# A change to a kernel

A Trainium2 kernel in raw Bass. Each change is traced through the code before it is run; then its result is given, and at the end why.

## The inputs

From the reference program:

~~~python
D_MODEL = 1024
BATCH = 1
SEQ = 1024
DEPTH = 1
HG_HEADS = 4
HG_DK = 128
HG_DV = 128
HG_WIDTH = HG_HEADS * HG_DK
HG_CHUNK = 64
DA_HEADS = 4
DA_HEAD = 64
DA_VDIM = 2 * DA_HEAD
DA_QK_WIDTH = DA_HEADS * 2 * DA_HEAD
DA_WIDTH = DA_HEADS * DA_VDIM
Q_BLOCK = 128
ROPE_THETA = 10000.0
N_GROUPS = 4
EXPERTS_PER_GROUP = 8
N_EXPERTS = N_GROUPS * EXPERTS_PER_GROUP
TOP_K = 2
D_FF_EXPERT = 512
MOE_BLOCK = 128
EPS = 1e-6
IN_COLS = 4 * HG_WIDTH + 2 * DA_QK_WIDTH + DA_WIDTH + 2 * D_MODEL
HEAD_DIM = 64
MIX_WIDTH = D_MODEL
A_HEADS = (MIX_WIDTH // 2) // HEAD_DIM
A_KV_HEADS = 2
A_GROUP = A_HEADS // A_KV_HEADS
B_HEADS = (MIX_WIDTH // 2) // HEAD_DIM
WINDOW = 128
BLOCK = 128
D_FF = 4 * D_MODEL
A_Q_W = A_HEADS * HEAD_DIM
A_KV_W = A_KV_HEADS * HEAD_DIM
B_W = B_HEADS * HEAD_DIM
IN_SPLITS = tuple(np.cumsum([A_Q_W, A_KV_W, A_KV_W, B_W, B_W, B_W]).tolist())
IN_WIDTH = A_Q_W + 2 * A_KV_W + 3 * B_W + B_HEADS
_drawn_inputs = setup_inputs
def setup_inputs(seed=0):
    out = dict(first_inputs(seed))
    for name, value in second_inputs(seed + 1).items():
        if name != "x":
            out[name + "_2"] = value
    return out
def setup_inputs(seed=0):
    import zlib
    import numpy as np
    out = dict(_drawn_inputs(seed))
    spreads = {}
    factors = {'hg_out_norm': 3.116,
     'b_router_group': 3.491,
     'attn_norm_g_2': 5.658,
     'q_norm_a_2': 8.0,
     'k_norm_a_2': 8.0,
     'sink_logits_2': 193.978,
     'q_norm_b_2': 8.0,
     'k_norm_b_2': 8.0,
     'mlp_norm_g_2': 3.506}
    for name, (base, spread) in spreads.items():
        noise = np.random.default_rng([zlib.crc32(name.encode()), seed]).standard_normal(out[name].shape)
        drawn = base * np.exp(spread * noise) if base else spread * noise
        out[name] = __import__('jax').numpy.asarray(drawn.astype(out[name].dtype))
    for name, factor in factors.items():
        out[name] = (out[name] * factor).astype(out[name].dtype)
    return out
~~~

## The kernel

This version passes the check below. Parts that the changes do not touch are left out, as marked.

~~~python
from contextlib import ExitStack
import math
import numpy as np
import concourse.bass as bass
import concourse.mybir as mybir
from concourse.alu_op_type import AluOpType as ALU
ACT = mybir.ActivationFunctionType
AX = mybir.AxisListType
F32, F32R, BF16, I32 = mybir.dt.float32, mybir.dt.float32r, mybir.dt.bfloat16, mybir.dt.int32
P = 128
S, D = 1024, 1024
NT, ND = S // P, D // P
# ... lines 13 to 27 left out
HD, AH, AKV, BH = 64, 8, 2, 8
# ... lines 29 to 31 left out
RING = 4
# ... lines 33 to 53 left out
RINGS, CONST, ACTS, FREE, XRES = 0, 24, 32, 96, 175
class Env:
    def __init__(self, nc, ctx, dram):
# ... lines 57 to 61 left out
        self.bank = [self.pair[i // 2][:, i % 2 * N:i % 2 * N + N] for i in range(8)]
# ... lines 63 to 73 left out
        self.sems, self.kept_sems = [], []
    def sem(self, name):
        self.nsem += 1
        self.sems.append(self.nc.alloc_semaphore(name=f"{name}_{self.nsem}"))
        return self.sems[-1]
    def recycle_sems(self):
        self.nc.clear_and_free_semaphores([s for s in self.sems if s not in self.kept_sems])
        self.nc.all_engine_barrier()
        self.sems, self.kept_sems = self.kept_sems, []
def keep_clock(pe, v, bank, n):
    for _ in range(n):
        pe.matmul(v.bank[bank][:, 0:P], v.ident[:, :], v.ident[:, :], start=True, stop=True)
# ... lines 86 to 88 left out
class FirstColumns:
    BETWEEN = 3
    def __init__(self, v, w, cols, gain, raw_kb, hi_kb, lo_kb, gain_kb, small_kb, ready, free, link_name):
# ... lines 92 to 98 left out
        self.hi_done, self.lo_done = sem("first_hi_done"), sem("first_lo_done")
# ... lines 100 to 114 left out
    def low(self, dve, ks):
        for k in ks:
            dve.wait_ge(self.hi_done, k + 1)
            dve.tensor_tensor(self.lo[:, k, :], self.raw_of(k), self.hi[:, k, :].bitcast(F32), ALU.subtract).then_inc(self.lo_done, 1)
# ... lines 119 to 160 left out
    def multiply(self, pe, t):
# ... lines 162 to 166 left out
        for k in range(ND):
            if t == 0:
                pe.wait_ge(self.lo_done, k + 1)
# ... lines 170 to 175 left out
    def tensor(self, pe):
        keep_clock(pe, self.v, 7, self.SPARE[0])
        self.turn(pe, 0)
        keep_clock(pe, self.v, 7, self.SPARE[1])
        for t in range(NT):
            self.multiply(pe, t)
class FirstOfInput(FirstColumns):
    SPARE = (20, 10)
# ... lines 184 to 234 left out
class FirstOfBlock2(FirstColumns):
    SPARE = (38, 10)
# ... lines 237 to 301 left out
        self.after = None
        self.units = range(*rows_) if kind == "nat" else range(2 * (cols // P))
class Ring:
    def __init__(self, v, cols=N):
        self.v, self.cols = v, cols
        self.landed = [v.sem(f"w_landed{i}") for i in range(RING)]
        self.hi_done, self.lo_done = v.sem("w_hi_done"), v.sem("w_lo_done")
    def load_first(self, sp, tiles):
        for i in range(RING):
            (ap, c0, c1), = tiles[i].parts
# ... lines 312 to 317 left out
    def low_first(self, pool):
        for i in range(RING):
            pool.wait_ge(self.hi_done, i + 1)
            c = slice(0, self.cols)
            pool.tensor_tensor(self.v.w_lo[:, i, c], self.v.w_raw[:, i, c], self.v.w_hi[:, i, c].bitcast(F32), ALU.subtract).then_inc(self.lo_done, 1)
# ... lines 323 to 325 left out
class LastColumns:
    BETWEEN = 5
    def __init__(self, v, w, gain, act, raw_kb, hi_kb, lo_kb, gain_kb, junk_kb, xs_kb, start, free, freed, xs=4, junk_dt=F32):
# ... lines 329 to 338 left out
        self.hi_done, self.lo_done = sem("last_hi_done"), sem("last_lo_done")
        self.out_done, self.added, self.squared = sem("last_out"), sem("last_added"), sem("last_squared")
        self.ms_done, self.rt_done, self.xs_done, self.turned = sem("ms_done"), sem("rt_done"), sem("xs_done"), sem("turned")
    def load(self, sp):
        for s, count in self.start:
            sp.wait_ge(s, count)
# ... lines 345 to 352 left out
    def low(self, pool):
        for k in range(ND):
            pool.wait_ge(self.hi_done, k + 1)
            pool.tensor_tensor(self.lo[:, k, :], self.raw[:, k, :], self.hi[:, k, :].bitcast(F32), ALU.subtract).then_inc(self.lo_done, 1)
    def multiply(self, pe, t, between=None):
# ... lines 358 to 364 left out
        for k in range(ND):
            if t == 0:
                pe.wait_ge(self.lo_done, k + 1)
# ... lines 368 to 410 left out
class RouterColumns(LastColumns):
# ... lines 412 to 430 left out
            pe.wait_ge(self.xs_done, 2 * t + h + 1)
            if t < 2:
                pe.wait_ge(self.free, self.freed + b + 1)
            else:
                pe.wait_ge(read, 2 * (t - 2) + h + 1)
            for c in range(4):
                k = 4 * h + c
                mm = pe.transpose(self.v.bank[b][:, c * P:(c + 1) * P], self.slot(t)[:, k * P:(k + 1) * P], self.v.ident[:, :])
            mm.then_inc(self.turned, 1)
    def inverse(self, dve, then, t):
        c = slice(t, t + 1)
        dve.wait_ge(self.squared, t + 1)
        dve.tensor_scalar(self.ms[:, c], self.ss[:, c], 1.0 / D, EPS, ALU.mult, ALU.add).then_inc(self.ms_done, 1)
        dve.wait_ge(self.rt_done, t + 1)
        inverse_root(dve, then, self.r[:, c], self.ms[:, c], self.rt[:, c], self.tmp[:, c])
# ... lines 446 to 452 stand in the diff
    landed, hi_done, lo_done, used = ring.landed, ring.hi_done, ring.lo_done, sem("w_used")
    ready, free = sems
# ... lines 455 to 461 stand in the diff
                if i >= RING:
                    sp.wait_ge(lo_done, i - RING + 1)
                for ap, c0, c1 in turns[i][0].parts:
                    sp.dma_start(v.w_raw[:, i % RING, c0:c1], ap).then_inc(landed[i % RING], 16)
            if head:
                head.sync(sp)
            if prelude:
                prelude.sync(sp)
            if sp_before:
                sp_before(sp)
            for i, (tile, units, n) in enumerate(turns):
                if i >= started:
                    load(sp, i)
                for f in sp_steps.get(n, ()):
                    f(sp)
            if tail:
                tail.sync(sp)
        count, arrived, spent, n_used, n_banks = [0] * RING, [], [], 0, NT if head else 0
        for i, (tile, units, n) in enumerate(turns):
            count[i % RING] += 16 * len(tile.parts)
            arrived.append(count[i % RING])
# ... lines 483 to 488 left out
        def _(act):
# ... lines 490 to 495 left out
            if head:
                head.scalar(act)
            if prelude:
                prelude.scalar(act)
            for i, (tile, units, n) in enumerate(turns):
                if i >= started:
                    high(act, i)
                for f in act_steps.get(n, ()):
                    f(act)
            if act_after:
                act_after(act)
            if tail:
                tail.scalar(act)
        @block.gpsimd
        def _(pool):
            def low(pool, i):
                cols = turns[i][0].cols
                pool.wait_ge(hi_done, i + 1)
                pool.tensor_tensor(v.w_lo[:, i % RING, :cols], v.w_raw[:, i % RING, :cols],
                                   v.w_hi[:, i % RING, :cols].bitcast(F32), ALU.subtract).then_inc(lo_done, 1)
            if head:
                head.gpsimd(pool)
            for i, (tile, units, n) in enumerate(turns):
                if i >= started:
                    low(pool, i)
                for f in pool_steps.get(n, ()):
                    pool.wait_ge(lo_done, n + 1)
                    f(pool)
            if pool_after:
                pool_after(pool)
            if tail:
                tail.gpsimd(pool)
        @block.vector
        def _(dve):
            if head:
                head.vector(dve)
            if prelude:
                prelude.vector(dve)
            dve_program(dve)
            if tail:
                tail.vector(dve)
        @block.tensor
        def _(pe):
            freed = [0] * 8
            banks = 0
            if head:
                freed[0], freed[1], banks = NT - 1, NT, NT
                head.tensor(pe)
                pe.wait_ge(head.act_lo_done, 2 * NT)
            if prelude:
                prelude.tensor(pe)
                for s, count in prelude.ready:
                    pe.wait_ge(s, count)
            for i, (tile, units, n) in enumerate(turns):
                pe.wait_ge(lo_done, i + 1)
# ... lines 551 to 554 left out
                for u in units:
# ... lines 556 to 559 left out
                        t = slice(u * P, (u + 1) * P)
                        out = v.bank[b][:, :tile.cols]
                        prods = [(hi[:, tile.k, t], w_hi), (hi[:, tile.k, t], w_lo), (lo[:, tile.k, t], w_hi)]
                    else:
                        half, c = divmod(u, len(units) // 2)
                        c, t = slice(c * P, c * P + P), slice(half * N, half * N + N)
                        out = v.bank[b][:, :]
                        prods = [(w_hi[:, c], hi[:, tile.k, t]), (w_hi[:, c], lo[:, tile.k, t]), (w_lo[:, c], hi[:, tile.k, t])]
                    for j, (left, right) in enumerate(prods):
                        mm = pe.matmul(out, left, right, start=(tile.first and j == 0), stop=(tile.last and j == 2))
                    if tile.last:
                        banks += 1
                        freed[b] = banks
                        mm.then_inc(ready, 1)
                    elif u == units[-1]:
# ... lines 575 to 580 stand in the diff
    return w[k * P:(k + 1) * P, c0:c1]
def group(kind, w, k_tiles, c0, c1, act, k0=0, b0=0, rows_=(0, NT)):
    return [Tile(kind, [(rows(w, k, c0, c1), 0, c1 - c0)], c1 - c0, act, k0 + k, k == 0, k == k_tiles - 1, b0, rows_)
            for k in range(k_tiles)]
SQUARES = 4
class Heads:
    def __init__(self, v, name, dst, heads, at_kb):
        at, sem = v.mem.at, v.sem
        self.dst, self.h = dst, heads
        self.sq = at(name + "_sq", at_kb, [P, heads * HD])
        self.ss = at(name + "_ss", at_kb + 2, [P, NT, heads])
        self.rt = at(name + "_rt", at_kb + 2.25, [P, NT, heads])
        self.r = at(name + "_r", at_kb + 2.5, [P, NT, heads])
        self.tmp = at(name + "_tmp", at_kb + 2.75, [P, NT, heads])
        self.ms_done, self.rt_done = sem(name + "_ms"), sem(name + "_rt")
# ... lines 596 to 648 left out
GATE_BLOCKS, HG_BLOCKS = 2 * ND, ND
BLOCK_MM = 3 * ND
class GateColumns:
    def __init__(self, v):
# ... lines 653 to 662 left out
        self.hi_done, self.lo_done = sem("gate_hi_done"), sem("gate_lo_done")
        self.ready, self.read = sem("gate_ready"), sem("gate_read")
        self.stored = [sem(f"gate_stored{i}") for i in range(2)]
        self.drop_to = 2 * HG_BLOCKS + 12
# ... lines 667 to 672 left out
    def bank_of(self, n):
        if n < 2 * HG_BLOCKS:
            return (1, 5)[n % 2]
        return (7, 1)[n % 2] if n < self.drop_to else 7
    def read_before(self, n):
        same = [m for m in range(n) if self.bank_of(m) == self.bank_of(n) and (m < 2 * HG_BLOCKS) == (n < 2 * HG_BLOCKS)]
        return same[-1] + 1 if same else 0
    def load(self, sp, b):
        if b >= 3:
            sp.wait_ge(self.lo_done, b - 1)
# ... lines 683 to 689 left out
    def low(self, pool, b):
        pool.wait_ge(self.hi_done, b + 1)
        pool.tensor_tensor(self.lo_of(b), self.raw_of(b), self.hi_of(b).bitcast(F32), ALU.subtract).then_inc(self.lo_done, 1)
    def matmuls(self, pe):
        v = self.v
        for n in range(2 * GATE_BLOCKS):
            b, half = divmod(n, 2)
            t = slice(half * N, half * N + N)
            pe.wait_ge(self.lo_done, b + 1)
# ... lines 699 to 720 left out
def project1_stage(v):
# ... lines 722 to 725 left out
    tiles = []
    for name in order[1:]:
        tiles += group("tr" if name in ("hq", "hf") else "nat", w_in, ND, COL[name], COL[name] + N, act_ops)
# ... lines 729 to 739 left out
    v.gates = GateColumns(v)
# ... lines 741 to 769 left out
    def keep_values(act):
        act.wait_ge(free, 8 * (index["dv"] + 1))
        act.dma_start(rows_of(d["dv"]), v.dv[:, :, :]).then_inc(dv_kept, 16)
# ... lines 773 to 784 left out
    after(index["hf"], 4, keep_values)
# ... lines 786 to 791 left out
    def act_after(act):
        v.gates.high(act, 0)
    def pool_after(pool):
        v.gates.low(pool, 0)
    def dve_program(dve):
# ... lines 797 to 803 left out
        def norm(name, heads, gain, before, meanwhile=None):
# ... lines 805 to 836 left out
    dense_stage(v, tiles, dve_program, steps, act_after, sp_before=load_tables, sp_steps={30: [first_constants], len(tiles) - 4: [first_gate_weights]}, sems=(ready, free),
                pool_after=pool_after,
                head=FirstOfInput(v, ready, free, keep_dq))
# ... lines 840 to 907 left out
def hgrn_stage(v):
    nc, at, sem, d = v.nc, v.mem.at, v.sem, v.d
    gates = v.gates
# ... lines 911 to 914 left out
    scT = at("scT", o + 32, [P, 2, NT, CHUNK])
    st = at("state", o + 36, [P, NCH, P])
    small = o + 48
    ssum, root, inv, itmp = (at(f"o_{n}", small + 0.75 + 0.125 * i, [P, HG_H, NT]) for i, n in enumerate(("ssum", "root", "inv", "tmp")))
    link, ops = sem("dve_link"), hg.ops
    scores, scT_done, tr_done, rows_done = sem("scores"), sem("scT_done"), sem("tr_done"), sem("rows_done")
    u_done, state_done, o_done = sem("u_done"), sem("state_done"), sem("o_done")
    o_squared, o_gated = sem("o_squared"), sem("o_gated")
    sum_done, root_done, normed, zero = sem("sum_done"), sem("root_done"), sem("normed"), sem("zero")
    hog_in = [sem(f"hog_in{i}") for i in range(HG_H)]
    v.hg_kept, v.rows_in = sem("hg_kept"), sem("qk_rows_in")
    FILL = [(0, 6, 14, 16, 14, 14)] + 3 * [(20, 6, 14, 16, 12, 14)]
    def head(x, h):
        return x[:, :, h * HG_D:(h + 1) * HG_D]
    def by_tile(x):
# ... lines 930 to 936 stand in the diff
            for b in range(HG_BLOCKS):
                gates.load(sp, b + 2)
                if b == HG_BLOCKS - 2:
                    sp.dma_start(v.dq_rows[:, :], d["dq"][0:P, :]).then_inc(v.rows_in, 16)
                    sp.dma_start(v.dk_rows[:, :], d["dk"][0:P, :]).then_inc(v.rows_in, 16)
                for n in (2 * b, 2 * b + 1):
                    gates.store(sp, n)
        @block.scalar
        def _(act):
            def rows(h):
                for half in range(2):
                    n = 2 * h + half
                    act.wait_ge(tr_done, n + 1)
                    if h:
                        act.wait_ge(u_done, 2 * h)
# ... lines 952 to 1003 left out
        def _(pool):
# ... lines 1005 to 1013 left out
            for h in range(HG_H):
                pool.wait_ge(normed, h + 1)
                pool.dma_start(d["o_hg"][:, h * HG_D:(h + 1) * HG_D].rearrange("(t p) c -> p t c", p=P), head(v.hv, h)).then_inc(v.hg_kept, 16)
        @block.vector
        def _(dve):
# ... lines 1019 to 1040 left out
            def gated(h):
                dve.wait_ge(hog_in[h], 16)
                for half in range(2):
                    dve.wait_ge(o_squared, 2 * h + half + 1)
                    t = slice(4 * half, 4 * half + 4)
                    dve.tensor_tensor(head(v.hv, h)[:, t, :], v.bank[6 + half][:, :].rearrange("p (t c) -> p t c", t=4),
# ... lines 1047 to 1051 left out
            def norms(n, h0, h1):
# ... lines 1053 to 1056 left out
                for h in range(h0, h1):
                    x = head(v.hv, h)
# ... lines 1059 to 1089 left out
        def _(pe):
# ... lines 1091 to 1100 left out
            for h in range(HG_H):
# ... lines 1102 to 1130 left out
                    mm.then_inc(u_done, 1)
                pe.wait_ge(scT_done, h + 1)
                for half in range(2):
                    fill(FILL[h][4 + half])
                    if h:
                        pe.wait_ge(o_gated, 2 * h - 1 + half)
                    mine = range(8 * half, 8 * half + 8)
                    for tt in range(4 * half, 4 * half + 4):
                        pair = (2 * tt, 2 * tt + 1)
                        for c in pair:
                            r = chunk_rows(c)
                            pe.matmul(out_of(c), scT[r, h % 2, tt, :], v.hv[r, tt, hc], start=True, stop=(c == 0))
                        for c in pair:
                            if c:
                                pe.wait_ge(state_done, NCH * h + c)
# ... lines 1146 to 1151 stand in the diff
        pe.matmul(pair[:, c], q_hi, k_hi[:, c], start=True, stop=False)
        mm = pe.matmul(pair[:, c], q_both, k_both[:, c], start=False, stop=(c.stop < nk))
    return pe.matmul(pair[:, nk - P:nk], v.ident_bf[:, :], v.mask_bf[:, :], start=False, stop=True)
def diff_attention_stage(v):
    nc, at, sem, d = v.nc, v.mem.at, v.sem, v.d
    gates = v.gates
    dv = at("dv_rows", FREE, [P, NT, DA_W])
    aT = at("aT", FREE + 16, [P, 2, S])
    q_at = (FREE + 24, FREE + 96)
    q_dup = [at(f"q_dup{i}", q_at[i], [P, 2, DA_H, P], F32R) for i in range(2)]
    q_lo = [at(f"q_lo{i}", q_at[i] + 4, [P, 2, DA_H, P], F32R) for i in range(2)]
    o = at("o_da", FREE + 32, [P, NT, DA_W])
    v.o_da = o
    k_both = at("k_both", FREE + 48, [P, 2, DA_H, S], F32R)
    probs = at("probs", FREE + 80, [P, 2, 2, S])
# ... lines 1167 to 1177 left out
    first_kept = len(v.sems)
    v.branch_ring = ring = Ring(v, BRANCH_W)
    v.kept_sems = v.sems[first_kept:]
# ... lines 1181 to 1193 left out
    FIRST_FILL, FILL = 16, (20, 20, 18, 14, 9, 6, 4, 1)
    fills = [(FILL[i] // 2, FILL[i] - FILL[i] // 2) for i, _ in units]
    FIRST = 2 * HG_BLOCKS
    total = np.cumsum([FIRST_FILL] + [x for pair in fills for x in pair]).tolist()
    full_at = [next(j for j, n in enumerate(total) if n >= BLOCK_MM * (m + 1)) for m in range(FIRST)]
    parts = {(p, f): [FIRST + m for m in range(FIRST) if full_at[m] == 1 + 2 * p + f] for p in range(n_units) for f in range(2)}
    done_by = [parts[p, 0] + parts[p, 1] for p in range(n_units)]
    def half_rows(a):
        return slice(a * DA_D, (a + 1) * DA_D)
    def starts_of(i):
        return units.index((i, 0))
    def hg_part(x, t):
        return x[:, 0:4, t * P:(t + 1) * P]
    def hg_bank(t):
        return v.bank[t % 4].rearrange("p (c t) -> p c t", c=4)
# ... lines 1209 to 1215 stand in the diff
            with nc.allow_non_contiguous_dma("gains by partition"):
                sp.dma_start(v.out_gains[:, 0:1], d["hg_out_norm"].rearrange("o p -> p o")).then_inc(lam_loaded, 16)
                sp.dma_start(v.out_gains[:, 1:2], d["da_out_norm"].rearrange("o p -> p o")).then_inc(lam_loaded, 16)
            for t in range(NT):
                sp.dma_start(dv[:, t, :], d["dv"][t * P:(t + 1) * P, :]).then_inc(dv_in[t], 16)
            gates.load(sp, HG_BLOCKS + 2)
            for p, (i, h) in enumerate(units):
                t = i + 2 if h == 2 else 1
                if p == 0 or h == 2 and t < NT:
                    sp.wait_ge(tr_ready, 2 * t)
                    sp.dma_start(v.dq_rows[:, :], d["dq"][t * P:(t + 1) * P, :]).then_inc(v.rows_in, 16)
                    sp.dma_start(v.dk_rows[:, :], d["dk"][t * P:(t + 1) * P, :]).then_inc(v.rows_in, 16)
                if p == n_units - 1:
                    sp.wait_ge(gates.lo_done, GATE_BLOCKS)
                    ring.load_first(sp, branch_tiles(v, 0))
# ... lines 1231 to 1246 left out
        def _(act):
# ... lines 1248 to 1307 left out
            out(n_units - 3)
            act.activation(root[:, 0, 0:1], v.ident[:, 0:1], ACT.Sqrt)
            hg_high(0)
            hg_high(1)
            turn_out(n_units - 1)
            hg_high(2)
            out(n_units - 2)
            hg_high(3)
            ring.high_first(act)
            out(n_units - 1)
            act.wait_ge(sum_done, 1)
            act.activation(root[:, :, :], ssum[:, :, :], ACT.Sqrt).then_inc(root_done, 1)
            for t in range(4, NT):
                hg_high(t)
            for i in range(2):
# ... lines 1323 to 1328 stand in the diff
                    pool.wait_ge(q_zero, 2 * i + a + 1)
            for b in range(HG_BLOCKS + 1, GATE_BLOCKS):
                gates.low(pool, b)
            ring.low_first(pool)
        @block.vector
        def _(dve):
            done, then = chain(dve, link)
            def prepare(t):
                dve.wait_ge(q_split, 4 * t + 4)
                for a in range(2):
                    r = half_rows(a)
                    dve.tensor_tensor(q_lo[t % 2][r, a, :, :], heads(LOW, r), q_dup[t % 2][r, a, :, :].bitcast(F32), ALU.subtract).then_inc(q_low, 1)
                dve.wait_ge(k_high, 2 * t + 2)
                for a in range(2):
                    r, other = half_rows(a), half_rows(1 - a)
# ... lines 1344 to 1398 left out
        def _(pe):
# ... lines 1400 to 1488 left out
            keep_clock(pe, v, 7, 22)
def turn_rows(v, chunk, order=None, load=None, gains=None, scale=None):
    nc, sem = v.nc, v.sem
    order = order or [(t, h) for t in range(NT) for h in range(2)]
    turned, hi_done, lo_done = sem("turned"), sem("hi_done"), sem("lo_done")
# ... lines 1494 to 1509 left out
    def vector(dve):
# ... lines 1511 to 1513 left out
        for n in range(2 * NT):
# ... lines 1515 to 1518 left out
            if gains is None:
                dve.tensor_tensor(part(v.act_lo, n), bank(n), hi, ALU.subtract).then_inc(lo_done, 1)
            else:
                g = order[n][1]
                dve.scalar_tensor_tensor(out=part(v.act_lo, n), in0=bank(n), scalar=gains[:, g:g + 1], in1=hi,
                                         op0=ALU.mult, op1=ALU.subtract).then_inc(lo_done, 1)
    def tensor(pe):
        for n in range(2 * NT):
            t, h = order[n]
            if n >= 8:
                pe.wait_ge(lo_done, n - 7)
            if load and h == 0:
                pe.wait_ge(rows_in[t], 16)
            if scale and h == 1:
                pe.wait_ge(scaled, t + 1)
# ... lines 1534 to 1539 stand in the diff
    c0, c1, act = g * BRANCH_W, (g + 1) * BRANCH_W, (v.act_hi, v.act_lo)
    return (group("tr", v.d["w_branch_hg"], HG_W // P, c0, c1, act, 0, 0) +
            group("tr", v.d["w_branch_da"], DA_W // P, c0, c1, act, HG_W // P, 4))
def branch_stage(v):
    nc, at, sem, d = v.nc, v.mem.at, v.sem, v.d
    v.mix_hi, v.mix_lo = at("mix_hi", FREE, [P, ND, S], F32R), at("mix_lo", FREE + 32, [P, ND, S], F32R)
    hg = at("hg_part", FREE + 64, [P, 8, N])
    gate = at("gate", FREE + 80, [P, 8, N])
    m = at("m", FREE + 96, [P, 2, N])
    W = BRANCH_W
    tiles = []
    for g in range(D // W):
        tiles += branch_tiles(v, g)
    n_branch = len(tiles)
    tiles += group("nat", d["w_out"], ND, 0, N, (v.mix_hi, v.mix_lo))
# ... lines 1555 to 1574 left out
    sp_steps = {n: [load_gate(n)] for n in range(len(used))}
    act_steps = {n: [open_gate(n)] for n in range(len(used))}
# ... lines 1577 to 1583 left out
    for g in range(D // W - 1):
        act_steps[8 * (g + 1) + 2].append(hi_part(g))
    act_steps[n_branch + 2] = [hi_part(D // W - 1)]
    def dve_program(dve):
        done, then = chain(dve, link)
        for g in range(D // W):
            for side in range(2):
                for u in range(4):
# ... lines 1592 to 1598 left out
                    if i >= 2:
                        dve.wait_ge(lo_done, i - 1)
# ... lines 1601 to 1611 left out
    lo_done = sem("mix_lo_done")
    for k in range(ND):
        tiles[n_branch + k].after = (lo_done, 4 * (k // 2) + 2 + k % 2 + 1)
    def load_x(sp):
        sp.wait_ge(lo_done, 4 * (D // W))
        sp.dma_start(v.xres[:, :, :], d["x"].rearrange("(t p) c -> p t c", p=P)).then_inc(x_in, 16)
    sp_steps[n_branch + ND - 1] = [load_x]
    def low(dve, i):
# ... lines 1620 to 1622 left out
        dve.tensor_tensor(v.mix_lo[:, c, t], m[:, i % 2, :], v.mix_hi[:, c, t].bitcast(F32), ALU.subtract).then_inc(lo_done, 1)
# ... lines 1624 to 1654 left out
    pe_steps = {n: [turn_da(2 * n), turn_da(2 * n + 1)] for n in range(4)}
    for n, ts in {0: (0, 1), 1: (2, 3), 2: (4, 5), 4: (6, 7)}.items():
        act_steps[n] = [da_high(t) for t in ts] + act_steps[n]
    tiles[4].after = (da_lo, NT)
    def nothing(eng):
        pass
    dense_stage(v, tiles, dve_program, act_steps, sp_steps=sp_steps, sems=(ready, free), ring=v.branch_ring, pe_steps=pe_steps,
                prelude=Prelude(nothing, nothing, da_rows, nothing, []),
                tail=router_rows(v, RouterColumns(v, d["w_out"], d["norm_moe"], (v.mix_hi, v.mix_lo), ACTS, ACTS + 48, ACTS + 32,
                                                FREE + 64, FREE + 68, RINGS + 8, [(ready, n_branch)], free, n_branch)))
def router_rows(v, last):
# ... lines 1666 to 1678 left out
    def sync(sp):
# ... lines 1680 to 1687 left out
        sp.wait_ge(last.lo_done, ND)
# ... lines 1689 to 1723 left out
        then(dve.tensor_tensor(lg[:, :, :], lg[:, :, :], bias[:, :].unsqueeze(1).broadcast_to([P, NT, ALL]), ALU.add))
    def tensor(pe):
        def logits(t):
            pe.wait_ge(xT_done, 2 * t + 2)
            if t == 0:
                pe.wait_ge(const_in, 64)
                pe.wait_ge(last.free, last.freed + LOGITS + 1)
            for k in range(ND):
                mm = pe.matmul(v.bank[LOGITS][:, t * ALL:(t + 1) * ALL], xT[:, t % 2, k, :], wr[:, k, :], start=(k == 0), stop=(k == ND - 1))
            mm.then_inc(logit, 1)
        for t in range(NT):
            last.multiply(pe, t, (lambda: last.turn(pe, t - 1, xT_done)) if t else None)
            if t:
                logits(t - 1)
        keep_clock(pe, v, 7, 2)
# ... lines 1739 to 1744 stand in the diff
def expert_memory(v):
    at, sem = v.mem.at, v.sem
    v.w_raw_e = [at(f"w_raw{r}", ACTS + 8 * r, [P, EXPERT_COLS]) for r in range(EXPERT_TILES)]
    v.w_landed = [sem(f"w_landed{r}") for r in range(EXPERT_TILES)]
    v.xg = [at(f"xg{i}", RINGS + 4 * i, [P, D]) for i in range(2)]
    v.xg_set = sem("xg_set")
    o = ACTS + 8 * EXPERT_TILES
    v.e_hi = [at(f"w_hi{s}", o + 8 * s, [P, EXPERT_COLS], F32R) for s in range(EXPERT_SLOTS)]
    v.e_hi_done, v.x_in = sem("w_hi_done"), [sem(f"x_in{i}") for i in range(2)]
    v.idx_set, v.idx_seen = sem("idx_set"), sem("idx_seen")
    v.g_exp, v.p_exp = at("g_exp", CONST + 4, [P, NT * NG]), at("p_exp", CONST + 4.25, [P, NT])
    v.g_sum, v.p_sum = at("g_sum", CONST + 4.5, [P, NT]), at("p_sum", CONST + 4.75, [P, NT])
    v.idx = [at(f"idx{i}", CONST + 6 + 0.125 * i, [P, 2], I32) for i in range(4)]
    v.y_out = [sem(f"y_out{i}") for i in range(2)]
def set_index(v, pool, j, slots, count):
    pool.tensor_copy(v.idx[j][:, :], slots).then_inc(v.idx_set, 1)
    pool.wait_ge(v.idx_set, count)
# ... lines 1762 to 1775 left out
def router_stage(v):
# ... lines 1777 to 1789 left out
    A = [at(f"route{i}", f + 31 + i, [P, NT * NE]) for i in range(12)]
# ... lines 1791 to 1808 left out
    with nc.Block(no_gpsimd_drain=True) as block:
        @block.gpsimd
        def _(pool):
# ... lines 1812 to 1823 left out
            for s, count in v.xn_stored:
                pool.wait_ge(s, count)
# ... lines 1826 to 1839 left out
        def _(dve):
# ... lines 1841 to 1874 left out
            count, more, upto = A[4][:, 0:NE], A[5][:, 0:NE], A[6][:, 0:NE]
            then(dve.tensor_copy(count, v.bank[1][:, 0:NE]))
            c3 = cmp_[:, :].rearrange("p (e n) -> p e n", n=NT - 1)
            then(dve.tensor_tensor(c3, count.unsqueeze(2).broadcast_to([P, NE, NT - 1]), f_tile[:, 1:].unsqueeze(1).broadcast_to([P, NE, NT - 1]),
# ... lines 1879 to 1926 left out
        def _(pe):
            pe.wait_ge(v.table_in, 48)
            pe.wait_ge(ones_set, 2)
            keep_clock(pe, v, 7, 26)
            pe.wait_ge(chosen, 1)
            def own(x, t):
                return x[:, t * NE:(t + 1) * NE]
            for t in range(NT):
                mm = pe.matmul(v.bank[1][:, 0:NE], ones_16[:, :], own(taken, t), start=(t == 0), stop=(t == NT - 1))
            mm.then_inc(ranked, 1)
            for t in range(NT):
                for earlier in range(t):
                    pe.matmul(own(v.bank[0], t), ones_16[:, :], own(taken, earlier), start=(earlier == 0), stop=False)
                mm = pe.matmul(own(v.bank[0], t), upper_16[:, :], own(taken, t), start=(t == 0), stop=True)
            mm.then_inc(ranked, 1)
            keep_clock(pe, v, 7, 34)
            for a in range(TOPK * NT):
# ... lines 1944 to 1950 stand in the diff
    KD, KF = D // P, FF // P
    first_sem = len(v.sems)
    head = v.block2_head = FirstOfBlock2(v)
    v.kept_sems = v.sems[first_sem:]
    raw = v.w_raw_e
    o = ACTS + 8 * TILES
    hi = v.e_hi
    lo = [at(f"w_lo{s}", o + 8 * (SLOTS + s), [P, COLS], F32R) for s in range(SLOTS)]
    o += 16 * SLOTS
    hid = at("hid", o, [P, FF])
    silu = at("silu", o + 2, [P, FF])
    hidT = [at(f"hidT{i}", o + 4 + 2 * i, [P, KF, P], F32R) for i in range(2)]
    y = [at(f"y{i}", o + 8 + 4 * i, [P, D]) for i in range(2)]
    xg = v.xg
    xT = [[at(f"xT{i}{j}", RINGS + 8 + 8 * i + 4 * j, [P, KD, P], F32R) for j in range(2)] for i in range(2)]
# ... lines 1966 to 1969 left out
    hi_done, lo_done, w_used = v.e_hi_done, sem("w_lo_done"), sem("w_used")
# ... lines 1971 to 1977 left out
    with nc.Block(no_gpsimd_drain=True) as block:
        @block.sync
        def _(sp):
# ... lines 1981 to 1985 left out
            def block_loads(i, p, more):
                b = 2 * i + p
                e = expert(bass.ds(b, 1))
                for c in (6, 7):
                    sp.wait_ge(lo_done, PAIR * i + 6 * p + c - TILES + 1)
                    load(e, c, "w2")
                e = expert(bass.ds(b + 1, 1))
                for c in (8, 9):
                    sp.wait_ge(lo_done, PAIR * i + 6 * p + c - TILES + 1)
                    load(e, c, "w3")
                if more:
                    e = expert(bass.ds(b + 2, 1))
                    for c in (10, 11):
                        sp.wait_ge(lo_done, PAIR * i + 6 * p + c - TILES + 1)
# ... lines 2000 to 2005 left out
            for c in (10, 11):
                sp.wait_ge(lo_done, PAIR * n_loops + c - TILES + 1)
                load(e, c, "w2")
            head.load_half(sp, 1)
            head.load_gain(sp)
            sp.wait_ge(x_turned, 4 * n_loops + 4)
            head.load_half(sp, 0)
        @block.gpsimd
        def _(pool):
            n_loops = loops(pool)
            def index(j, slots, count):
                set_index(v, pool, j, slots, count)
# ... lines 2018 to 2021 left out
            def block_rows(i, p, more, count):
                b = 2 * i + p
                if more:
                    pool.wait_ge(x_turned, 2 * b + 2)
                    pool.wait_ge(x_in[p], 16 * i + 16)
                    index(p, v.slots[:, bass.ds(b + 2, 1), :].rearrange("p o c -> p (o c)"), count)
                    gather(p)
                    count = count + 1
                pool.wait_ge(y_out[p], 16 * i + 16)
                pool.sem_inc(y_seen, 1)
                index(2 + p, v.slots[:, bass.ds(b, 1), :].rearrange("p o c -> p (o c)"), count)
# ... lines 2033 to 2043 left out
        def _(act):
# ... lines 2045 to 2050 left out
            def x_high(p, count):
                for h in range(2):
                    act.wait_ge(x_turned, count + h + 1)
# ... lines 2054 to 2095 left out
            head.high(act, range(ND))
            y_copy(1, n_loops, PAIR * n_loops + 12)
        @block.vector
        def _(dve):
            _, then = chain(dve, link)
            def low(i, c):
                dve.wait_ge(hi_done, PAIR * i + c + 1)
                dve.tensor_tensor(lo[c % SLOTS][:, :], raw[c % TILES][:, :], hi[c % SLOTS][:, :].bitcast(F32), ALU.subtract).then_inc(lo_done, 1)
            def x_low(p, count):
                for h in range(2):
                    dve.wait_ge(x_hi, count + h + 1)
# ... lines 2107 to 2151 left out
            head.low(dve, range(ND))
        @block.tensor
        def _(pe):
# ... lines 2155 to 2164 left out
            def up(i, c, p, bank):
                half = c % 2
                pe.wait_ge(lo_done, PAIR * i + c + 1)
# ... lines 2168 to 2177 left out
            def down(i, c):
                half = c % 2
                pe.wait_ge(lo_done, PAIR * i + c + 1)
# ... lines 2181 to 2202 left out
            keep_clock(pe, v, 5, 8)
# ... lines 2204 to 2206 left out
            keep_clock(pe, v, 5, 5)
# ... lines 2208 to 2218 left out
            keep_clock(pe, v, 5, 4)
            turn_h(b)
            keep_clock(pe, v, 5, 9)
# ... lines 2222 to 2225 left out
            keep_clock(pe, v, 5, 18)
QA_W, KVA_W, B_W = AH * HD, 2 * AKV * HD, BH * HD
COL2 = dict(zip(("qa", "kva", "qb", "kb", "vb", "f"), np.cumsum([0, QA_W, KVA_W, B_W, B_W, B_W]).tolist()))
KVF_W = KVA_W + BH
# ... lines 2230 to 2272 left out
        for b, bank in enumerate(banks):
# ... lines 2274 to 2295 left out
        for b, bank in enumerate(banks if step < 2 else ()):
# ... lines 2297 to 2342 left out
def project2_stage(v):
# ... lines 2344 to 2348 left out
    HALF_ROWS = NT // 2
    tiles = [Tile("nat", [(rows(w, k, COL2["kva"], COL2["kva"] + KVA_W), 0, KVA_W), (rows(w, k, COL2["f"], COL2["f"] + BH), KVA_W, KVF_W)],
                  KVF_W, act_ops, k, k == 0, k == ND - 1) for k in range(ND)]
    for name in order[2:4]:
        tiles += group("nat", w, ND, COL2[name], COL2[name] + N, act_ops)
    for first in (0, HALF_ROWS):
        tiles += group("nat", w, ND, COL2["vb"], COL2["vb"] + N, act_ops, rows_=(first, first + HALF_ROWS))
# ... lines 2356 to 2368 left out
    head = v.block2_head
    ready, free, link, tables = head.ready, head.free, sem("dve_link"), sem("tables")
# ... lines 2371 to 2376 left out
    def save_xres(sp):
        sp.wait_ge(head.added, NT)
# ... lines 2379 to 2400 left out
    def keep_values(first):
        def f(act):
            for t in range(first, first + HALF_ROWS):
                act.wait_ge(ready, 8 * index["vb"] + t + 1)
                act.activation(v.vb[:, t, :], v.bank[t - first][:, :], ACT.Copy).then_inc(free, 1)
        return f
# ... lines 2407 to 2412 left out
    def turn_first(t, step, banks, *waits):
        def f(pe):
            for s, count in waits:
                pe.wait_ge(s, count)
# ... lines 2417 to 2419 left out
    def after_both(t, step):
        return (ops.prep_act, ops.act_upto[t, step]), (ops.prep_dve, ops.dve_upto[t, step])
    kb_scaled = heads["kb"].scaled
    pe_steps = {24: [cumulate],
# ... lines 2424 to 2426 left out
                34: [turn_first(1, 0, EARLY, *after_both(0, 0))],
                36: [turn_first(1, 1, LATE, (kb_scaled, 2), *after_both(0, 1))]}
    banks_of = {(0, 2): EARLY, (0, 0): EARLY, (0, 1): LATE, (1, 0): EARLY, (1, 1): LATE}
    steps = {8 + 2: [forget_exp], 8 + 3: [forget_ln], 8 + 4: [heads["qa"].root, heads["kva"].root],
             16 + 2: [squares_of("qb")], 16 + 5: [heads["qb"].root],
             24 + 2: [squares_of("kb")], 24 + 5: [heads["kb"].root, exp_table],
             32 + 2: [keep_values(0)]}
# ... lines 2434 to 2438 left out
    pool_steps = {}
    for n, (t, step) in ((30, (0, 2)), (33, (0, 0)), (35, (0, 1)), (37, (1, 0)), (39, (1, 1))):
        steps.setdefault(n, []).append(lambda act, t=t, step=step: ops.act_part(act, t, step, banks_of[t, step]))
        if step < 2:
            pool_steps.setdefault(n, []).append(both_copied(t, step))
# ... lines 2444 to 2446 left out
    head.copy = keep_qa
    def dve_program(dve):
# ... lines 2449 to 2500 left out
            done(dve.memset(v.kb[:, t, :, HD + 4:].rearrange("p h (a j) -> p h a j", a=2)[:, :, :, t:t + 1], 1.0))
        dve.wait_ge(attention_in, 48)
        for g, r in enumerate((slice(HD, P), slice(0, HD))):
            done(dve.memset(v.qaT[g][r, :, :], 0.0))
        done(dve.memset(v.R[:, :, :, :], 0.0))
        done(dve.memset(v.ones_b[:, :], 1.0))
        dve.tensor_tensor(v.upto[:, :], v.upto[:, :], v.ident[:, :], ALU.add).then_inc(tables_set, 1)
        takes("kb")
        ops.columns(dve, done, then)
        heads["kb"].inverse(dve, then)
        scale(3, "kb", range(4))
        ops.dve_part(dve, 0, 0, EARLY)
        scale(3, "kb", range(4, 6))
        ops.dve_part(dve, 0, 1, LATE)
# ... lines 2515 to 2522 stand in the diff
        self.keys, self.exps = (i + 1) * P, n
        self.width, self.apart = n * self.keys, self.keys if n == 1 or N % self.keys == 0 else N
        self.blocks = [(a * self.keys + j * P, j, a, j == 0, j == i) for a in range(n) for j in range(i + 1)]
    def in_pair(self, a):
        return slice(a * self.apart, a * self.apart + self.keys)
class WindowUnit:
    def __init__(self, g, i):
        self.g, self.i, self.window = g, i, True
        self.keys = min(2, i + 1) * P
        self.width, self.exps = self.keys * (AH // AKV), AH // AKV + 1
        first = max(0, i - 1)
        self.blocks = [(a * self.keys + (j - first) * P, j, a, j == first, j == i) for a in range(AH // AKV) for j in range(first, i + 1)]
def attention2_stage(v):
    nc, at, sem, d = v.nc, v.mem.at, v.sem, v.d
# ... lines 2537 to 2558 left out
        forget_at.append(starts[i] + units[starts[i]:].index(forget[0]))
    n_units = len(units)
    exped_upto = np.cumsum([0] + [u.exps for u in units]).tolist()
    halves = [-(-u.width // N) for u in units]
    high_upto = np.cumsum([0] + [n - 1 for n in halves]).tolist()
    LOW, HIGH = v.bank[4], v.bank[5]
    at_unit = {windows_at[1] - 3: (1, 2)}
    for t in range(2, NT):
        before = min(7, starts[t] - starts[t - 1])
        for step, p in enumerate((starts[t] - before, starts[t] - before // 2 + before // 7 - before // 6, windows_at[t] - 3)):
            at_unit[p] = (t, step)
    link = sem("dve_link")
    alibi_in = sem("alibi_in")
    scored, maxed, exped = sem("scored"), sem("maxed"), sem("exped")
    turned_low, turned_high, low_read, high_read = sem("turned_low"), sem("turned_high"), sem("low_read"), sem("high_read")
# ... lines 2574 to 2580 stand in the diff
        @block.scalar
        def _(act):
            def turn_out(p):
                act.wait_ge(turned_low, p + 1)
                if p >= 2:
                    act.wait_ge(weighed, p - 1)
                c = min(units[p].width, N)
                act.activation(aT[:, p % 2, :c], LOW[:, :c], ACT.Copy).then_inc(low_read, 1)
            for p, u in enumerate(units):
                if p >= 2:
                    turn_out(p - 2)
                act.wait_ge(maxed, p + 1)
                s, q = p % 4, probs[:, p % 3, :]
                if u.window:
                    for a in range(HALF):
# ... lines 2596 to 2679 left out
        def _(pe):
# ... lines 2681 to 2716 left out
                    bank = (LOW, HIGH)[c // N]
                    mm = pe.transpose(bank[:, c % N:c % N + P], probs[:, p % 3, c:c + P], v.ident[:, :])
                    if c + P == min(u.width, N):
                        mm.then_inc(turned_low, 1)
                if halves[p] > 1:
                    mm.then_inc(turned_high, 1)
            def weigh(p):
                u = units[p]
                free_banks(p)
                if p >= 2:
                    pe.wait_ge(weigh_read, p - 1)
                for c, j, a, first, last in u.blocks:
                    if u.window:
                        vals, w = v.kvf[:, j, AKV * HD:2 * AKV * HD], P
                    else:
# ... lines 2732 to 2746 stand in the diff
                    weigh(p - 3)
            turn(n_units - 2)
            weigh(n_units - 3)
# ... lines 2750 to 2755 stand in the diff
        return (v.out_a if k < 4 else v.out_b)[:, t, k % 4 * P:(k % 4 + 1) * P]
    act = (v.act_hi, v.act_lo)
    tiles = group("nat", d["w_out_2"], ND, 0, N, act)
    ready, free, x_in = sem("bank_ready"), sem("bank_free"), sem("x_in")
    prelude = turn_rows(v, mixers)
    def load_x(sp):
        sp.dma_start(v.xres[:, :, :], d["xres"].rearrange("(t p) c -> p t c", p=P)).then_inc(x_in, 16)
    def dve_program(dve):
        dve.wait_ge(x_in, 16)
        for t in range(NT):
            dve.wait_ge(ready, t + 1)
            x = v.xres[:, t, 0:N]
            dve.tensor_tensor(x, v.bank[t], x, ALU.add).then_inc(free, 1)
    last = LastColumns(v, d["w_out_2"], d["mlp_norm_g_2"], act, FREE, FREE + 16, FREE + 32, FREE + 48, FREE + 52, FREE + 54,
                       prelude.ready, free, 0, xs=2, junk_dt=BF16)
    dense_stage(v, tiles, dve_program, sp_steps={RING: [load_x]}, sems=(ready, free), prelude=prelude, tail=mlp_rows(v, last, ready))
class Rounds:
    A, B, C = ("11", "S1", "S2", "S4", "S3", "12", "22"), ("11", "T1", "T2", "22", "T3", "21", "T4"), ("11", "22", "12", "12", "22", "11", "21")
    SUMMED_APART = (0, 1, 2, 4)
    PARTS, RING, PRODUCTS = 14, 3, 7
# ... lines 2776 to 2839 left out
    def b_source(self, q):
        r, p, h = self.of(q)
        return self.weights(r, {"T1": "11", "T2": "11", "T3": "12", "T4": "11"}.get(self.B[p], self.B[p]), h)
# ... lines 2843 to 2945 left out
def mlp_rows(v, last, ready):
# ... lines 2947 to 2958 left out
    def scalar(act):
# ... lines 2960 to 2964 left out
        for t in range(NT):
# ... lines 2966 to 2968 left out
            if t == 4:
                act.wait_ge(last.lo_done, ND)
# ... lines 2971 to 2979 left out
    def vector(dve):
        _, then = chain(dve, sem("dve_link"))
        for t in range(NT):
            last.add(dve, t)
            last.norm(dve, then, t)
            if t == 5:
                dve.wait_ge(last.lo_done, ND)
# ... lines 2987 to 2999 left out
def mlp_stage(v):
# ... lines 3001 to 3014 left out
    with nc.Block() as block:
# ... lines 3016 to 3036 left out
        def _(act):
# ... lines 3038 to 3059 left out
            for q in range(LAST):
# ... lines 3061 to 3063 left out
                for g in copies_at.get(q, ()):
                    copy(g)
                for g in rectified_at.get(q, ()):
# ... lines 3067 to 3076 left out
        def _(dve):
# ... lines 3078 to 3163 left out
            for q in range(LAST):
# ... lines 3165 to 3171 left out
                for g in sums_at.get(q, ()):
# ... lines 3173 to 3204 left out
def constants_stage(v):
    nc, d = v.nc, v.d
    loaded, made = v.sem("constants"), v.sem("constants_bf")
    with nc.Block() as block:
# ... lines 3209 to 3289 left out
~~~

## The check

Each version is built for the chip and then run in the instruction-level simulator with its race detector on. The run must end, and the outputs must be finite and agree with the reference within bounds. A version can fail by a data race, a semaphore race, a deadlock, NaN or inf, wrong values, a read of memory that it has not written, or a refusal by the build. The simulator fills memory that was never written with NaN and refuses most reads of bytes that still belong to an earlier tile.

## Change 1, to the kernel above

~~~diff
--- before.py
+++ after.py
@@ -446,7 +446,7 @@
     def scale(self, dve, t):
         dve.wait_ge(self.turned, 2 * t + 2)
         dve.tensor_scalar(self.slot(t), self.slot(t), self.r[:, t:t + 1], None, ALU.mult).then_inc(self.scaled, 1)
-def dense_stage(v, tiles, dve_program, act_steps=None, act_after=None, sp_before=None, sp_steps=None, sems=None, prelude=None, tail=None, ring=None, head=None, pool_after=None, pool_steps=None, pe_steps=None):
+def dense_stage(v, tiles, dve_program, act_steps=None, act_after=None, sp_before=None, sp_steps=None, sems=None, prelude=None, tail=None, ring=None, head=None, pool_after=None, pool_steps=None, pe_steps=None, pe_after=None):
     nc, sem = v.nc, v.sem
     started = RING if ring else 0
     ring = ring or Ring(v)
@@ -455,7 +455,7 @@
     act_steps, sp_steps = act_steps or {}, sp_steps or {}
     pool_steps, pe_steps = pool_steps or {}, pe_steps or {}
     turns = [(tile, tile.units, n) for n, tile in enumerate(tiles)]
-    with nc.Block() as block:
+    with nc.Block(no_gpsimd_drain=True) as block:
         @block.sync
         def _(sp):
             def load(sp, i):
@@ -575,6 +575,8 @@
                         mm.then_inc(used, 1)
                 for f in pe_steps.get(n, ()):
                     f(pe)
+            if pe_after:
+                pe_after(pe)
             if tail:
                 tail.tensor(pe)
 def rows(w, k, c0, c1):
@@ -930,7 +932,7 @@
         return x.rearrange("p (t c) -> p t c", c=HG_D)
     def own_sum(c):
         return v.bank[(2, 3)[c % 2]][:, (c // 2 % 4) * P:(c // 2 % 4 + 1) * P]
-    with nc.Block() as block:
+    with nc.Block(no_gpsimd_drain=True) as block:
         @block.sync
         def _(sp):
             gates.load(sp, 1)
@@ -1146,6 +1148,7 @@
                                 mm = pe.matmul(out_of(c), q_dec[h % 2][:, c * CHUNK:(c + 1) * CHUNK], st[:, c - 1, :], start=False, stop=True)
                     mm.then_inc(o_done, 1)
             fill(2 * HG_BLOCKS * BLOCK_MM - done[0])
+            keep_clock(pe, v, 4, 18)
 def split_scores(pe, v, pair, q_hi, k_hi, q_both, k_both, nk):
     for c0 in range(0, nk, N):
         c = slice(c0, min(c0 + N, nk))
@@ -1209,7 +1212,7 @@
     def prepares(p):
         i, h = units[p]
         return i + 1 if h == 1 and i + 1 < NT else None
-    with nc.Block() as block:
+    with nc.Block(no_gpsimd_drain=True) as block:
         @block.sync
         def _(sp):
             sp.dma_start(lam_in[:, :, :], d["da_lambda"].rearrange("(o a) c -> o a c", o=1).broadcast_to([P, 4, DA_D])).then_inc(lam_loaded, 16)
@@ -1323,6 +1326,7 @@
                 act.wait_ge(gates.stored[i], 16 * GATE_BLOCKS)
         @block.gpsimd
         def _(pool):
+            pool.wait_ge(gates.lo_done, HG_BLOCKS + 1)
             for i in range(2):
                 for a in range(2):
                     pool.memset(q_lo[i][half_rows(1 - a), a, :, :].bitcast(F32), 0.0).then_inc(q_zero, 1)
@@ -1534,6 +1538,8 @@
             for c in range(4):
                 mm = pe.transpose(v.bank[n % 8][:, c * P:(c + 1) * P], chunk(t, 4 * h + c), v.ident[:, :])
             mm.then_inc(turned, 1)
+        pe.wait_ge(lo_done, 2 * NT - 7)
+        keep_clock(pe, v, 0, 12)
     return Prelude(sync, scalar, vector, tensor, [(hi_done, 2 * NT), (lo_done, 2 * NT)])
 BRANCH_W = 2 * P
 def branch_tiles(v, g):
@@ -1739,6 +1745,7 @@
         last.turn(pe, NT - 1, xT_done)
         keep_clock(pe, v, 7, 5)
         logits(NT - 1)
+        keep_clock(pe, v, 7, 8)
     return Tail(sync, scalar, gpsimd, vector, tensor)
 EXPERT_TILES, EXPERT_COLS, EXPERT_SLOTS = 6, 4 * N, 4
 N_FIRST = NG + NE8 + NSLOT_BLK + NT + NBLK // 2 + P + NBLK + 2 * NE
@@ -1944,7 +1951,7 @@
                 pe.wait_ge(hot_made, 3 + a // NT)
                 mm = pe.matmul(v.bank[2][:, 0:2 * NBLK], hot_row[:, a, :], hot_y[:, a, :, :].rearrange("p i n -> p (i n)"), start=(a == 0), stop=(a == TOPK * NT - 1))
             mm.then_inc(slotted, 1)
-            keep_clock(pe, v, 7, 12)
+            keep_clock(pe, v, 7, 20)
 def experts_stage(v):
     nc, at, sem, d = v.nc, v.mem.at, v.sem, v.d
     TILES, SLOTS, COLS = EXPERT_TILES, EXPERT_SLOTS, EXPERT_COLS
@@ -2515,8 +2522,12 @@
         scale(3, "kb", range(6, NT))
         ops.dve_part(dve, 1, 0, EARLY)
         ops.dve_part(dve, 1, 1, LATE)
+    def spare(pe):
+        for s, count in after_both(1, 0):
+            pe.wait_ge(s, count)
+        keep_clock(pe, v, 5, 4)
     dense_stage(v, tiles, dve_program, steps, sp_before=load_tables, sp_steps={RING: [save_xres], 20: [load_attention]}, sems=(ready, free), head=head,
-                act_after=keep_values(HALF_ROWS), pool_steps=pool_steps, pe_steps=pe_steps)
+                act_after=keep_values(HALF_ROWS), pool_steps=pool_steps, pe_steps=pe_steps, pe_after=spare)
 class ForgetUnit:
     def __init__(self, h, n, i):
         self.h, self.n, self.i, self.window = h, n, i, False
@@ -2574,7 +2585,7 @@
     weighed, weigh_read = sem("weighed"), sem("weigh_read")
     def prepares(p):
         return at_unit.get(p)
-    with nc.Block() as block:
+    with nc.Block(no_gpsimd_drain=True) as block:
         @block.sync
         def _(sp):
             sp.dma_start(alibi[1][:, :, :], d["alibi"][:, HALF:2 * HALF, :]).then_inc(alibi_in, 16)
@@ -2732,15 +2743,18 @@
                         vals, w = v.vb[:, j, (u.h + a) * HD:(u.h + a + 1) * HD], HD
                     mm = pe.matmul(v.bank[6 + p % 2][:, a * w:(a + 1) * w], aT[:, p % 2, c:c + P], vals, start=first, stop=last)
                 mm.then_inc(weighed, 1)
+            SPARE, UNUSED = {1: (3, 0), 2: (4, 6), 3: (3, 0)}, 3
             in_banks = None
             for p in range(n_units):
                 scores(p)
+                keep_clock(pe, v, UNUSED, SPARE.get(p, (0, 0))[0])
                 in_banks = prepares(p - 1) or in_banks
                 if p >= 2:
                     if in_banks:
                         ops.wait_prepared(pe, *in_banks)
                         in_banks = None
                     turn(p - 2)
+                keep_clock(pe, v, UNUSED, SPARE.get(p, (0, 0))[1])
                 if prepares(p):
                     prepare(*prepares(p), after=p - 2)
                 if p >= 3:
@@ -2750,6 +2764,7 @@
             turn(n_units - 1)
             weigh(n_units - 2)
             weigh(n_units - 1)
+            keep_clock(pe, v, 0, 10)
 def output2_stage(v):
     sem, d = v.sem, v.d
     def mixers(t, k):
~~~

### Trace

1. Hunks in order.
- `dense_stage` gains `pe_after`, run on TensorE after the tile loop and before `tail`; its Block takes `no_gpsimd_drain=True`.
- `hgrn_stage`, `diff_attention_stage` and `attention2_stage` Blocks take the same flag.
- `hgrn_stage` ends with 18 matmuls into bank 4.
- GpSimd in `diff_attention_stage` first waits for `gates.lo_done >= HG_BLOCKS + 1`.
- `turn_rows` waits for `lo_done >= 2 * NT - 7`, then writes bank 0 twelve times.
- The router tail adds 8 matmuls in bank 7; `router_stage` goes from 12 to 20 there.
- `project2_stage` adds `spare`: waits from `after_both(1, 0)`, then 4 matmuls in bank 5.
- `attention2_stage` adds bank 3 matmuls around p = 1, 2, 3, and 10 in bank 0 at the end.

2. Operands and names. `keep_clock` issues `pe.matmul(v.bank[bank][:, 0:P], v.ident, v.ident, start=True, stop=True)`: 128 fp32 columns of one bank. `start=True` clears the written bits of that whole bank, not only those 128 columns. Each added call therefore needs a bank with no accumulation group open and no other engine reading it. `pe_after` defaults to None, so stages that do not pass it are unchanged by it.

3. Can the new GpSimd wait be met? HG_BLOCKS = ND = 8, so the target is 9. `pool_after` runs `v.gates.low(pool, 0)`, giving 1. The attention stage begins its own at `range(HG_BLOCKS + 1, GATE_BLOCKS)`, block 9, so blocks 1 to 8 belong to the stage before. The printed loads there are 1 and then `b + 2` for b = 0..7, which is 2 to 9, so block 8 has data. The count reaches 9 with no help from the instructions behind the wait. The lines of block 8's `low` call are left out, but `low(pool, 9)` waits `hi_done >= 10` and the numbering leaves no gap. No deadlock shows.

4. What does that wait order? The memsets of `q_lo[i]` now follow a GpSimd queue that was not drained. The Trainium skill's GPSIMD reference says consecutive Pool instructions are no barrier between the Q7 cores and that a completion semaphore is. Value 9 is the completion of `low(pool, 8)`, the ninth increment of one in-order stream, so earlier splits are finished before the memsets. This closes that pair.

5. Does the missing drain expose an `o_hg` store? `pool.dma_start(d["o_hg"]..., head(v.hv, h)).then_inc(v.hg_kept, 16)` may be in flight at the end of the block. The semaphore is stored on `v`, which makes it available to a later stage. The wait itself is among the left-out lines. The printed text neither shows a missing wait nor proves one; this stays a residual risk.

6. Ring splits in `dense_stage`. TensorE waits `lo_done >= i + 1` for every turn, so each tile split is complete before TensorE leaves the loop. `pool_after` in `project1_stage` is the exception: `low(pool, 0)` raises the gate's own `lo_done`. Its consumer waits `gates.lo_done >= b + 1`. That use is ordered without a drain. In the router tail, `last.low` increments `last.lo_done`, and `sp.wait_ge(last.lo_done, ND)` and `multiply` wait for it. Other work in the tail's `gpsimd` is left out; `router_stage` does wait over `v.xn_stored`.

7. `project2_stage` pool steps. `both_copied(t, step)` runs at n = 30 to 39 for steps 0 and 1, the last being (1, 1). Its body is left out. If it only relays copies into a semaphore there is nothing to drain; if it writes operands, `ops.wait_prepared` in the next stage is the candidate closer. The printed code does not decide it.

8. `turn_rows`, bank 0. Transposes for n = 0 and n = 8 use bank 0. VectorE raises `lo_done` once per n, so n = 8 is finished at 9, and 2 * 8 - 7 = 9. The low part subtracts `hi`, the ScalarE result of the same n, so ScalarE's read of bank 0 comes before VectorE's. n = 9..15 use banks 1..7. Bank 0 is free of readers, and later tiles start their own group there. The count matches exactly.

9. Router banks. `keep_clock(pe, v, 7, 5)` already stands between the last `turn` and `logits(NT - 1)`. LOGITS cannot be bank 7, because that call would overwrite the columns of t = 0..6 held there. The 8 new matmuls follow without TensorE giving bank 7 a result to be read. In `router_stage` the results lie in banks 0, 1 and 2; 20 writes to 7 touch none.

10. `spare`, bank 5. Second-half `vb` is read by `keep_values(4)` from `v.bank[t - first]`, banks 0..3, so the late ScalarE copies miss bank 5. Steps (0, 0) and (1, 0) use EARLY; (0, 1) and (1, 1) use LATE. `turn_first(1, 0, EARLY, *after_both(0, 0))` shows that `after_both` frees an EARLY bank, and `spare` waits for (1, 0), the last EARLY step. The wait is met by the ScalarE step at n = 37 and by `ops.dve_part(dve, 1, 0, EARLY)`, neither of which follows `spare`. The definition of EARLY is left out; bank 5 must be in it, and the wait chosen is consistent with that.

11. `hgrn_stage`, bank 4. Gate products use 1 and 5, state sums 2 and 3, outputs `6 + half`. Bank 4 would hold scores or transposes; before the last outputs TensorE waits `scT_done >= h + 1` and `state_done` up to the last chunk, after which no new product goes there in the printed text. The 18 matmuls come after the final `fill`.

12. `attention2_stage`. LOW and HIGH are 4 and 5, weighing uses `6 + p % 2`, leaving 0..3 for scores, evidently two pairs. For p = 2 the scores lie in the first pair. Bank 3 would belong to units 1 and 3: is it read then? That needs a width above N = 512. An early unit with keys = 128 and at most four parts has width 512 and stays in bank 2. The unit list is left out, so n cannot be formed; a window unit with i = 1 has width 2 * 128 * 4 = 1024, but `windows_at[1] - 3` is a position for preparing it, so that unit is at 3 or later. If it stood at 3 bank 3 would clash; this is the sharpest uncertainty. The extra 6 at p = 2 precede `prepare`, whose own banks are not printed.

13. Last bank 0 writes. `weigh(n_units - 1)` needs `turn(n_units - 1)`, which reads the probabilities of the last unit. ScalarE makes them in order after the scores are read, so bank 0 has no reader left.

14. Weighing. Every printed count closes. The riskiest new access is the bank 3 write around p = 1..3, with safety resting on the unseen widths; next is work left undrained on GpSimd. The explicit wait of step 3 and the waits of steps 8 and 10 cover their hazards exactly. The forecast is a pass, with a data race as the main alternative.

Verdict before the run: it passes the check (chance of passing: 75 in 100).

### Result

The version passed the check. It also gave the right result on a Trainium2 chip.

## Why change 1 passed

A near version failed with a data race:

~~~text
PsumBankConflict: PSUM bank conflict (core 0): PE WRITE(banks2) and the earlier DVE READ(banks2) both use PSUM bank 5, partitions 0-31, and nothing orders them: the earlier instruction is DVE instruction #1522 and engine PE is only synchronized with DVE instructions through #1516.
Prior Instruction I-11955 : DVE TensorTensor wait:S[prep_act_241]>=9 out=[dt.float32r@qb_both1_237_10840_set+66048:[[1024, 64], [1, 512]]] in=[dt.float32@banks2_set+512:[[1024, 64], [1, 512]], dt.float32@qb_hi1_235_10838_set+512:[[1024, 64], [1, 512]]] op=AluOpType.subtract  update:S[prep_dve_242]++1
[cut]
~~~

From that version to this one:

~~~diff
--- before.py
+++ after.py
@@ -2523,6 +2523,10 @@
         ops.dve_part(dve, 1, 0, EARLY)
         ops.dve_part(dve, 1, 1, LATE)
+    def spare(pe):
+        for s, count in after_both(1, 0):
+            pe.wait_ge(s, count)
+        keep_clock(pe, v, 5, 4)
     dense_stage(v, tiles, dve_program, steps, sp_before=load_tables, sp_steps={RING: [save_xres], 20: [load_attention]}, sems=(ready, free), head=head,
-                act_after=keep_values(HALF_ROWS), pool_steps=pool_steps, pe_steps=pe_steps, pe_after=lambda pe: keep_clock(pe, v, 5, 4))
+                act_after=keep_values(HALF_ROWS), pool_steps=pool_steps, pe_steps=pe_steps, pe_after=spare)
 class ForgetUnit:
     def __init__(self, h, n, i):
~~~

The easiest place to break was the four spare matmuls that `project2_stage` issues after its tile loop. They write columns `0:P` of bank 5. The prepare steps for the next stage's attention still read that bank, on ScalarE and VectorE.

`banks_of` gives `(1, 0)` to EARLY, and no later step in it uses EARLY. `spare` therefore waits on both counts of `after_both(1, 0)`, `ops.prep_act` and `ops.prep_dve`, before `keep_clock(pe, v, 5, 4)`.

The near version issued the same matmuls with no wait. Its message names a PE write and DVE instruction #1522, a `TensorTensor` subtract that reads `banks2` at +512 and raises `prep_dve_242`. PE was ordered only through #1516. That subtract likely belongs to step (1, 0), since it writes `qb_both1`. The only lines that differ are the two waits.

The rule comes from the message and from the PSUM skill page: two engines on one bank and quadrant must be ordered, and different columns do not help. The page says the chip raises `PSUM_COLLISION` and does not stall. The near version was not run on a chip.

The new waits cannot deadlock: the printed EARLY and LATE steps that raise the counts do not wait for `spare`.

The trace in hindsight. Step 10 decided it: it found the bank 5 readers, the last EARLY step and the wait that covers it. Step 14 ranked the risk elsewhere, on bank 3, so the real weak point was closed but not named as the riskiest.

Step 9 is false in "overwrite the columns of t = 0..6": `keep_clock` writes columns `0:P`, 128 of them. With at least 32 experts per row, those reach no further than t = 3. Step 7 is false in "n = 30 to 39 for steps 0 and 1": n = 30 is (0, 2), which gets no `both_copied` because of `if step < 2`, so these calls run at n = 33, 35, 37 and 39.

Steps 3, 5, 7, 8, 11 and 12 leaned in part on left-out lines; step 12 guessed the score banks and early widths. The near message confirms that a prepare step reads bank 5. The pass settles, for the simulator, the doubts about bank 3, the undrained GpSimd work and the `o_hg` store. The chip run gave the right result.

To carry over. When filler matmuls are added at the end of a stage, find the last reader of the bank they write on every other engine, and check that TensorE is ordered after that reader's completion first.
